# A change to a kernel

A Trainium2 kernel in Tile. Each change is traced through the code before it is run; then its result is given, and at the end why.

## The inputs

From the reference program:

~~~python
D_MODEL = 1024
BATCH = 1
SEQ = 1024
DEPTH = 1
HEAD_DIM = 64
SWA_Q_HEADS = 8
SWA_KV_HEADS = 2
SWA_GROUP = SWA_Q_HEADS // SWA_KV_HEADS
WINDOW = 128
FOX_HEADS = 4
MLA_HEADS = 4
MLA_Q_RANK = 256
MLA_KV_RANK = 128
MLA_NOPE_DIM = 64
MLA_ROPE_DIM = 32
MLA_V_DIM = 64
ROPE_THETA = 10000.0
REL_BUCKETS = 32
REL_MAX_DIST = 128
D_FF = 2816
CONV_WIDTH = 3
Q_BLOCK = 128
EPS = 1e-6
NEG_INF = -1e30
SWA_WIDTH = SWA_Q_HEADS * HEAD_DIM
FOX_WIDTH = FOX_HEADS * HEAD_DIM
MLA_WIDTH = MLA_HEADS * MLA_V_DIM
MIX_WIDTH = SWA_WIDTH + FOX_WIDTH + MLA_WIDTH
SWA_COLS = (SWA_Q_HEADS + 2 * SWA_KV_HEADS) * HEAD_DIM
FOX_COLS = 3 * FOX_HEADS * HEAD_DIM + FOX_HEADS
MLA_COLS = MLA_Q_RANK + MLA_KV_RANK + MLA_ROPE_DIM
IN_COLS = SWA_COLS + FOX_COLS + MLA_COLS
MLA_QK_DIM = MLA_NOPE_DIM + MLA_ROPE_DIM
kernel_name = "hymba_swa_fox_mla_convffn_trunk"
_drawn_inputs = setup_inputs
def setup_inputs(seed: int = 0) -> dict:
    key = jax.random.key(seed)
    ks = jax.random.split(key, 20)
    L, D = DEPTH, D_MODEL
    f32 = jnp.float32
    def nrm(k, shape, scale):
        return jax.random.normal(k, shape, f32) * scale
    def gain(k, shape):
        return 1.0 + 0.05 * jax.random.normal(k, shape, f32)
    return {
        "x": jax.random.normal(ks[0], (BATCH, SEQ, D), f32),
        "attn_pre_norm": gain(ks[1], (L, D)),
        "w_in": nrm(ks[2], (L, D, IN_COLS), D ** -0.5),
        "forget_bias": 2.0 + 0.5 * jax.random.normal(ks[3], (L, FOX_HEADS), f32),
        "swa_sinks": nrm(ks[4], (L, SWA_Q_HEADS), 0.5),
        "rel_bias": nrm(ks[5], (REL_BUCKETS, SWA_Q_HEADS), 0.5),
        "q_latent_norm": gain(ks[6], (L, MLA_Q_RANK)),
        "w_uq": nrm(ks[7], (L, MLA_Q_RANK, MLA_HEADS * MLA_QK_DIM), MLA_Q_RANK ** -0.5),
        "kv_latent_norm": gain(ks[8], (L, MLA_KV_RANK)),
        "w_ukv": nrm(ks[9], (L, MLA_KV_RANK, MLA_HEADS * (MLA_NOPE_DIM + MLA_V_DIM)), MLA_KV_RANK ** -0.5),
        "group_norm": gain(ks[10], (L, MIX_WIDTH)),
        "w_out": nrm(ks[11], (L, MIX_WIDTH, D), MIX_WIDTH ** -0.5),
        "attn_post_norm": gain(ks[12], (L, D)),
        "ffn_pre_norm": gain(ks[13], (L, D)),
        "w_up": nrm(ks[14], (L, D, 2 * D_FF), D ** -0.5),
        "conv_w": nrm(ks[15], (L, CONV_WIDTH, 2 * D_FF), CONV_WIDTH ** -0.5),
        "conv_b": nrm(ks[16], (L, 2 * D_FF), 0.02),
        "w_down": nrm(ks[17], (L, D_FF, D), D_FF ** -0.5),
        "ffn_post_norm": gain(ks[18], (L, D)),
    }
def setup_inputs(seed=0):
    import zlib
    import numpy as np
    out = dict(_drawn_inputs(seed))
    spreads = {}
    factors = {'swa_sinks': 8.0, 'q_latent_norm': 2.715, 'conv_b': 3.423}
    for name, (base, spread) in spreads.items():
        noise = np.random.default_rng([zlib.crc32(name.encode()), seed]).standard_normal(out[name].shape)
        drawn = base * np.exp(spread * noise) if base else spread * noise
        out[name] = __import__('jax').numpy.asarray(drawn.astype(out[name].dtype))
    for name, factor in factors.items():
        out[name] = (out[name] * factor).astype(out[name].dtype)
    return out
~~~

## The kernel

This version passes the check below. Parts that the changes do not touch are left out, as marked.

~~~python
from contextlib import ExitStack
import numpy as np
import concourse.bass as bass
import concourse.tile as tile
from concourse import mybir
from concourse._compat import with_exitstack
F32 = mybir.dt.float32
F32R = mybir.dt.float32r
BF16 = mybir.dt.bfloat16
AF = mybir.ActivationFunctionType
ALU = mybir.AluOpType
AX = mybir.AxisListType
PSUM = bass.MemoryType.PSUM
DRAM = bass.MemoryType.DRAM
P = 128
SEQ = 1024
D = 1024
NT = SEQ // P
NK = D // P
DFF = 2816
NC2 = DFF // P
EPS = 1e-6
NEG = -1e30
FORDER = ("K1a K1b Q1a Q1b rope CAa CAb CKa CKb Csq CBa CBb Qsq Css Crb k0 k1 Qss v0 v1 v2 v3 KAa Qrb KAb q0 q1 q2 q3 "
          "VAa VAb A2a SV A1a A1b A0a A0b A3a A3b MB A2b")
NFILL = (1, 3, 5)
# ... lines 27 to 33 stand in the diff
ENG = {"cth": "V", "ctl": "G", "uph": "V", "upl": "V", "dnh": "A", "dnl": "G", "tgh": "V", "tgl": "V", "woh": "A",
# ... lines 35 to 66 stand in the diff
    V, A, G, T = nc.vector, nc.scalar, nc.gpsimd, nc.tensor
    cst = ctx.enter_context(tc.tile_pool(name="cst", bufs=1))
    slots = ctx.enter_context(tc.tile_pool(name="slots", bufs=SLOTS))
    small = ctx.enter_context(tc.tile_pool(name="small", bufs=6))
    dram = ctx.enter_context(tc.tile_pool(name="dram", bufs=1, space=DRAM))
    ps2 = ctx.enter_context(tc.tile_pool(name="ps2", bufs=2, space=PSUM))
    ps1 = ctx.enter_context(tc.tile_pool(name="ps1", bufs=2, space=PSUM))
    def E(k):
        return {"A": A, "V": V, "G": G}[ENG[k]]
    def scale_by(dst, src, s, eng):
        if eng is A:
            A.mul(dst, src, s)
        else:
            eng.tensor_scalar(out=dst, in0=src, scalar1=s, scalar2=None, op0=ALU.mult)
    def S(name, dt=F32, shape=(P, 1024), tag="s", bufs=None):
        return slots.tile(list(shape), dt, tag=tag, name=name, bufs=bufs)
    def sm(name, w, dt=F32):
        return small.tile([P, w], dt, tag=f"sm{w}", name=name)
    def bank(name, tag="mm", shape=(P, 512)):
        tag = TAGS.get(name, tag)
        return (ps2 if tag == "sc" else ps1).tile(list(shape), F32, tag=tag, name=name)
    def banks(name, shape=(P, 1024)):
        return ps2.tile(list(shape), F32, tag="sc", name=name)
    def load(dst, src):
        dst = dst.bitcast(F32) if dst.dtype == F32R else dst
        src = src.bitcast(F32) if src.dtype == F32R else src
        nc.sync.dma_start(out=dst, in_=src)
    def const(name, shape, src, dt=F32):
# ... lines 95 to 97 left out
    def blk(i, n=P):
        return slice(i * n, (i + 1) * n)
    def rstd(dst, ssq, n):
        w = ssq.shape[-1]
        v = sm("var", w)
        V.tensor_scalar(out=v, in0=ssq, scalar1=1.0 / n, scalar2=EPS, op0=ALU.mult, op1=ALU.add)
        G.tensor_tensor(out=dst, in0=v, in1=mhalf[:, 0:w], op=ALU.pow)
    def square_sum(dst, src):
        for c in range(dst.shape[-1]):
            s = src[:, blk(c, 512)] if dst.shape[-1] > 1 else src
            j = small.tile([P, 512], BF16, tag="junk", name="junk", bufs=1)
            A.activation(j[:, 0:s.shape[-1]], s, AF.Square, accum_out=dst[:, c:c + 1])
# ... lines 110 to 115 left out
        V.tensor_tensor(out=dst, in0=h[:, :, 0], in1=h[:, :, 1], op=ALU.add)
    def copy_hi(dst, src, eng):
        if eng is V:
            V.tensor_copy(dst, src)
        else:
            A.copy(dst, src)
    def sub(dst, x, hi, eng=None):
        (eng or G).tensor_tensor(out=dst, in0=x, in1=hi.bitcast(F32), op=ALU.subtract)
    def mm3(ps, lh, ll, rh, rl, start, stop):
        T.matmul(ps, lhsT=lh, rhs=rh, start=start, stop=False)
        T.matmul(ps, lhsT=lh, rhs=rl, start=False, stop=False)
        T.matmul(ps, lhsT=ll, rhs=rh, start=False, stop=stop)
    KF0, QF0, CKV, CQ, KF1, QF1, KA, VA, QA = 0, 1, 2, 3, 5, 6, 7, 8, 9
    TG = 292
    wkeys = []
    ctile = {"K1": KF1, "Q1": QF1, "CK": CKV, "CA": CQ, "CB": CQ + 1, "KA": KA, "VA": VA}
    ctile.update({f"A{j}": QA + j for j in range(4)})
    for i in (KF0, QF0):
        wkeys.append((("ct", i), a["wqk"][i], 1024))
    for j in range(4):
        wkeys.append((("tg", j), a["wtg"][j], 2 * TG))
    forder = FORDER.split()
    for s in forder:
        if s[:2] in ctile and s[2] == "a":
            wkeys.append((("ct", ctile[s[:2]]), a["wqk"][ctile[s[:2]]], 1024))
        elif s == "k0":
            wkeys.append((("ukv", 0), a["w_ukv"], 512))
        elif s == "q0":
# ... lines 144 to 153 stand in the diff
    def w_ahead(ld, sp):
        while wpos[0] < min(ld, len(wkeys)):
            key, src, n = wkeys[wpos[0]]
            wpos[0] += 1
            wraw[key] = S("wraw")
            load(wraw[key][:, 0:n], src)
        while wpos[1] < min(sp, len(wkeys)):
            key, src, n = wkeys[wpos[1]]
            wpos[1] += 1
            raw = wraw.pop(key)[:, 0:n]
            hi, lo = S("wh", F32R), S("wl", F32R)
            if key[0] == "wo":
                scale_by(raw, raw, g_grp[:, key[1]:key[1] + 1], E("wog"))
            e = key[0] if key[0] in ("up", "dn", "tg", "wo") else "ct"
            copy_hi(hi[:, 0:n], raw, E(e + "h"))
            sub(lo[:, 0:n], raw, hi[:, 0:n], E(e + "l"))
            wsp[key] = (hi, lo)
    def W(key, ld=LD, sp=SP):
        j = windex[key]
        w_ahead(j + ld, j + sp)
        return wsp[key]
    pp = const("pp", [P, 27], a["pp"])
    g_pre, g_ql, g_kvl, g_grp, g_ffn = (pp[:, 0:8], pp[:, 8:10], pp[:, 10:11], pp[:, 11:19], pp[:, 19:27])
    mhalf = cst.tile([P, 8], F32, name="mhalf")
    V.memset(mhalf, -0.5)
    warm = cst.tile([P, 8], F32, name="warm")
# ... lines 180 to 187 stand in the diff
    hTh = [S(f"hTh{k}", F32R) for k in range(NK)]
    hTl = [S(f"hTl{k}", F32R) for k in range(NK)]
    R = S("R")
    def xT_load(c, k, n):
        raw = S("xTraw", F32, (P, 2, 512))
        load(raw[:, 0:n], a["xT"][:, k:k + n, blk(c, 512)])
        return [raw[:, j] for j in range(n)]
    def xT_split(c, k, raw):
        cs = blk(c, 512)
        A.activation(hTh[k][:, cs], raw, AF.Identity, scale=g_pre[:, k:k + 1])
        V.scalar_tensor_tensor(out=hTl[k][:, cs], in0=raw, scalar=g_pre[:, k:k + 1], in1=hTh[k][:, cs].bitcast(F32),
                               op0=ALU.mult, op1=ALU.subtract)
    def x_load(c):
        xts = [S("xt") for tt in range(4)]
        for tt in range(4):
# ... lines 203 to 211 left out
        ps = bank("bps", "tp")
        for tt in range(4):
# ... lines 214 to 217 left out
    def ct_mm(ps, i, c):
        wh, wl = W(("ct", i))
        cs = blk(c, 512)
# ... lines 221 to 223 left out
    def ct_evac(ps, i, c):
        if c == 0:
            ctmp[i] = S(f"ct{i}")
        if i in (QF0, QF1) or i >= QA:
            V.scalar_tensor_tensor(out=ctmp[i][:, blk(c, 512)], in0=ps, scalar=0.125, in1=R[:, blk(c, 512)],
                                   op0=ALU.mult, op1=ALU.mult)
        else:
            V.tensor_tensor(out=ctmp[i][:, blk(c, 512)], in0=ps, in1=R[:, blk(c, 512)], op=ALU.mult)
        if c == 1 and i not in (VA, CKV, CQ, CQ + 1):
            load(cd[i], ctmp[i])
    cd = dram.tile([13, P, SEQ], F32, name="cd")
    vfd = dram.tile([NT, P, 256], F32, name="vfd")
    mvd = dram.tile([NT, P, 256], F32, name="mvd")
    mqd = dram.tile([4, P, SEQ], F32, name="mqd")
    mkd = dram.tile([2, P, SEQ], F32, name="mkd")
    krd = dram.tile([64, SEQ], F32, name="krd")
    fqd = dram.tile([4, 4, SEQ], F32, name="fqd")
    fkd = dram.tile([4, 4, SEQ], F32, name="fkd")
# ... lines 242 to 247 stand in the diff
    for j in range(2):
        wsp[wkeys[j][0]] = w0[j][1:]
    wpos[0] = wpos[1] = 2
    def w0_load(j, c):
        load(w0[j][0][:, blk(c, 512)], wkeys[j][1][:, blk(c, 512)])
    def w0_split(j, c):
        raw, hi, lo = [w[:, blk(c, 512)] for w in w0[j]]
        copy_hi(hi, raw, V)
        sub(lo, raw, hi)
    w0_load(0, 0)
    raws = xT_load(0, 0, 1)
    w0_load(1, 0)
    raws += xT_load(0, 1, 1) + xT_load(0, 2, 2)
# ... lines 261 to 266 left out
    fb, sink = vecs[:, 0:4], vecs[:, 4:12]
# ... lines 268 to 271 left out
    with tc.manual_schedule(engines={A.engine, V.engine, G.engine}):
        for c in range(2):
            for k in range(NK):
# ... lines 275 to 279 left out
                for j, ps in enumerate((pk, pq)):
                    _, wh, wl = w0[j]
# ... lines 282 to 285 left out
    def tg_mm(ps, t):
        w = [W(("tg", j), 1, 1) for j in range(4)]
        for k in range(NK):
            wh, wl = w[k // 2]
            cs = blk(k % 2, TG)
# ... lines 291 to 294 left out
        ps = bank("pstg")
# ... lines 296 to 299 left out
        V.tensor_tensor(out=Z[:, :, t], in0=vt[:, 256:260], in1=fb, op=ALU.add)
# ... lines 301 to 317 left out
    def bias_line():
        rb = sm("rb", 8)
# ... lines 320 to 323 left out
        load(ml[0:8, 0:384], a["mline"])
        ps = bank("bps", "tp")
        T.matmul(ps[0:8, 0:384], lhsT=rb[0:32], rhs=ol[0:32, 0:384], start=True, stop=True)
        V.tensor_tensor(out=ml[0:8, 0:384], in0=ps[0:8, 0:384], in1=ml[0:8, 0:384], op=ALU.add)
# ... lines 328 to 334 stand in the diff
    identb = const("identb", [P, P], a["identb"], BF16)
    maskb = const("maskb", [P, P], a["maskb"], BF16)
    nsink = cst.tile([P, 8], F32, name="nsink")
    tc.keep_in_program_order(V.tensor_scalar(out=nsink, in0=sink, scalar1=-1.0, scalar2=None, op0=ALU.mult))
# ... lines 339 to 342 left out
    def forget():
        z = Z.rearrange("p h t -> p (h t)")
        e = sm("fe", 32)
        V.scalar_tensor_tensor(out=e, in0=z, scalar=-1.0, in1=z, op0=ALU.mult, op1=ALU.min)
        A.activation(e, e, AF.Exp)
        A.activation(e, e, AF.Ln, bias=ones[:, 0:1])
        lf = sm("flf", 32)
        V.scalar_tensor_tensor(out=lf, in0=z, scalar=0.0, in1=e, op0=ALU.min, op1=ALU.subtract)
# ... lines 351 to 356 left out
        ps = bank("fps", "tp")
# ... lines 358 to 367 left out
    def rope_k():
        cs = S("ropecs")
# ... lines 370 to 373 left out
        tmp = S("krt")
        t1, t2 = kr[:, :, 0:16], kr[:, :, 16:32]
# ... lines 376 to 382 left out
        for c in range(2):
            tp = bank("tpk", "tp")
# ... lines 385 to 391 left out
    def lat_split(j, c):
        cs = blk(c, 512)
# ... lines 394 to 397 left out
        V.scalar_tensor_tensor(out=lat[j][1][:, cs], in0=ctmp[j][:, cs], scalar=g, in1=lat[j][0][:, cs].bitcast(F32),
                               op0=ALU.mult, op1=ALU.subtract)
    def lat_sq(js):
        sq = [S("lsq") for j in js]
# ... lines 402 to 406 left out
    def lat_ssq(js):
        x = 0 if js[0] == CKV else 1
        sq = lat["sq", js[0]]
        ps = bank("psl", "tp")
# ... lines 411 to 415 left out
    def lat_rb(x):
# ... lines 417 to 419 left out
        for c in range(2):
            cs = blk(c, 512)
# ... lines 422 to 434 left out
    def mla_v(t2):
        wh, wl = W(("ukv", 0))
        ps = bank("psmv")
# ... lines 438 to 441 left out
        for j in range(2):
            A.mul(vt[:, j], ps[:, blk(j, 256)], rlat[:, 0, 2 * t2 + j:2 * t2 + j + 1])
        load(mvd[2 * t2:2 * t2 + 2].rearrange("j p c -> p j c"), vt)
    def mla_q(h):
        wh, wl = W(("uq", 0))
        qt = S("mqt")
        for c in range(2):
            ps = bank("psmq")
            for j in range(2):
                ws = slice(j * 512 + h * P, j * 512 + (h + 1) * P)
                mm3(ps, wh[:, ws], wl[:, ws], lat[CQ + j][0][:, blk(c, 512)], lat[CQ + j][1][:, blk(c, 512)], j == 0, j == 1)
            V.tensor_tensor(out=qt[:, blk(c, 512)], in0=ps, in1=rbl[1][:, blk(c, 512)], op=ALU.mult)
        load(mqd[h], qt)
    def dup(src, name):
        t = S(name)
# ... lines 457 to 467 stand in the diff
        if h % 2 == 0:
            vr = S("vr", F32, (P, NT, P))
            load(vr, src[:, :, 64 * h:64 * h + 128].rearrange("t p c -> p t c"))
            for e in range(2):
                v = S("v", F32R, (P, NT, P))
                es = blk(e, 64)
                copy_hi(v[:, :, 0:64], vr[:, :, es], E("vh"))
                sub(v[:, :, 64:128], vr[:, :, es], v[:, :, 0:64], E("vl"))
                vals[key, h + e] = v
        return vals[key, h]
    def fox_prep(h):
        rows = blk(h % 2, 64)
        el = E(f"fl{h}")
        kraw = dup(cd[(KF0, KF1)[h // 2], rows, :], "fkr")
        qraw = dup(cd[(QF0, QF1)[h // 2], rows, :], "fqr")
        kk, kl = S("fk", F32R), S("fkl", F32R)
# ... lines 484 to 491 left out
        heads["f", h] = dict(passes=[(q2, 128, kk), (qf, 68, kl)], v=values("f", h, vfd),
                             k=h // 2, e=h % 2, d=8 + h)
    def mla_prep(h):
# ... lines 495 to 499 left out
        copy_hi(kh, kraw, E("mk"))
        sub(kl, kraw, kh, E("ml"))
        qh, ql = S("mqh", F32R), S("mql", F32R)
        copy_hi(qh, qraw, E("mq"))
        sub(ql, qraw, qh, E("ml"))
        heads["m", h] = dict(passes=[(qh, 128, kh), (ql, 128, kh), (qh, 128, kl)], v=values("m", h, mvd),
# ... lines 506 to 514 stand in the diff
        return pt
    def add_halves(dst, src, e):
        es, xs = blk(e, 64), blk(1 - e, 64)
        t = small.tile([P, 256], F32, tag="ot", name="ot", bufs=2)
        tv = t if len(src.shape) == 2 else t.rearrange("p (a b) -> p a b", b=P)
        copy_hi(tv[es], src[xs], E("ah"))
        V.tensor_tensor(out=dst[es], in0=src[es], in1=tv[es], op=ALU.add)
    def dense_A(hd, pr):
        passes = hd["passes"]
        res = []
        sc = None
        for ii in range(2):
            i = 2 * pr + ii
# ... lines 528 to 533 left out
            elif n == 640:
                off = 128
            c0 = 0
            while c0 < n:
                c1 = min(n, (off + c0) // 512 * 512 + 512 - off)
                for x, (ql, rows, kl) in enumerate(passes):
                    T.matmul(sc[:, off + c0:off + c1], lhsT=ql[0:rows, blk(i)], rhs=kl[0:rows, c0:c1],
                             start=x == 0, stop=x == len(passes) - 1)
                    if c1 == n and x == 0:
                        T.matmul(sc[:, off + n - P:off + n], lhsT=identb, rhs=maskb, start=False, stop=False)
                c0 = c1
            s = sc[:, off:off + n]
# ... lines 546 to 552 stand in the diff
    def dense_B(hd, pr, pp_):
        acc = bank("accd")
        for jp in range(pr + 1):
            tp = bank("tpd", "tp")
            d = int(jp == pr)
            for jj in range(2):
                j = 2 * jp + jj
                for ii in range(2):
# ... lines 561 to 572 stand in the diff
    bias = [None, None]
    def make_bias():
        base = bd[0:1, 0:1]
        for g in range(2):
            bias[g] = S(f"bias{g}", F32, (P, 4, 256))
            load(bias[g], bass.AP(tensor=base.tensor, offset=base.offset + 4 * g * 384 + 127,
                                  ap=[[8 * 384 - 1, P], [384, 4], [1, 256]]))
    va = []
    def swa_values():
        va.extend(S(f"va{g}", F32R, (P, NT, P)) for g in range(2))
        for c in range(2):
            tp = bank("tpv", "tp", (P, 4, P))
            for tt in range(4):
                T.transpose(tp[:, tt], ctmp[VA][:, blk(4 * c + tt)], ident)
            for g in range(2):
                ts_ = blk(c, 4)
                src = tp[:, :, blk(g, 64)]
# ... lines 590 to 592 left out
    def swa_keys():
        for g in range(2):
            raw = dup(cd[KA, blk(g, 64), :], "skr")
            kk, kl = S("sk", F32R), S("skl", F32R)
# ... lines 597 to 601 left out
    def swa_q(n):
        raw = S("sqr", F32, (P, 8, P))
        src = cd[QA:QA + 4].rearrange("j (e r) c -> r (j e) c", e=2)[:, :, blk(n)]
        load(raw[0:64], src)
        load(raw[64:128], src)
        q = S("sq", F32R, (P, 8, P))
        copy_hi(q, raw, E("sq"))
        for g in range(2):
            rows, cols = blk(1 - g, 64), blk(g, 4)
            sub(q[rows, cols], raw[rows, cols], q[rows, cols], E("sql"))
        swq[n] = q
    def swa_A(n, g):
        kk, kl = swk[g]
        q = swq[n]
        sc = banks("scs", (P, 4, 256))
        k0 = 0 if n else 128
        ks = slice((n - 1) * P + k0, (n + 1) * P)
# ... lines 619 to 625 stand in the diff
        V.tensor_reduce(out=mx, in_=p[:, :, k0:], axis=AX.X, op=ALU.max, negate=True)
        V.tensor_tensor(out=nm, in0=mx, in1=nsink[:, gs], op=ALU.min)
        V.tensor_tensor(out=es, in0=sink[:, gs], in1=nm, op=ALU.add)
        A.activation(es, es, AF.Exp)
        for h in range(4):
            A.activation(p[:, h, k0:], p[:, h, k0:], AF.Exp, bias=nm[:, h:h + 1],
                         accum_out=den[:, n, 4 * g + h:4 * g + h + 1])
        V.tensor_tensor(out=den[:, n, gs], in0=den[:, n, gs], in1=es, op=ALU.add)
        return p
    def swa_B(n, g, p, oA):
        acc = bank("accs", "mm", (P, 4, P))
        ws = (0, 1) if n else (1,)
        for w in ws:
            tp = bank("tps", "tp")
            for h in range(4):
# ... lines 641 to 647 stand in the diff
    rga = cst.tile([P, NT], F32, name="rga")
    def mixed1(t, part, oA=None):
        on = S("on", F32, (P, 512))
        hs = blk(part, 8)
        rd = sm("rden", 8)
        V.reciprocal(rd, den[:, t, hs])
        tp = bank("tpo", "tp")
        for j in range(4):
            T.transpose(tp[:, blk(j)], oA[:, j] if part == 0 else oBC[t // 2][:, j, blk(t % 2)], ident)
        V.tensor_tensor(out=on.rearrange("p (h c) -> p h c", c=64), in0=tp.rearrange("p (h c) -> p h c", c=64),
                        in1=rd.rearrange("p (h o) -> p h o", o=1).broadcast_to([P, 8, 64]), op=ALU.mult)
        gs = (slice(0, 512),) if part == 0 else (slice(0, 256), slice(256, 512))
        sq = sm("gsq", len(gs))
        for j, g in enumerate(gs):
# ... lines 662 to 671 left out
    def mixed2(t, part):
        on = tokT[t, part]
        o = S("ohl", F32R, (P, 2, 4, P))
        tp = bank("tpo2", "tp")
# ... lines 676 to 685 left out
    def out_proj(t, part):
        wo = [W(("wo", 4 * part + k), 1, 1) for k in range(4)]
        o = tokT[t, part]
        first = t not in zt
# ... lines 690 to 692 left out
        for hf in range(2):
            hs = blk(hf, 512)
# ... lines 695 to 701 left out
            elif first:
                copy_hi(z[:, hs], ps, E("z"))
            else:
                V.tensor_tensor(out=z[:, hs], in0=ps, in1=z[:, hs], op=ALU.add)
    def post(t):
        z = zt.pop(t)
        xt = xr.pop(t)
        sq, r = sm("zsq", 1), sm("zr", 1)
        square_sum2(sq, [z])
        rstd(r, sq, D)
        V.scalar_tensor_tensor(out=z, in0=z, scalar=r, in1=env["gpost"], op0=ALU.mult, op1=ALU.mult)
        (V if t >= NT - 2 else E("pa")).tensor_tensor(out=z, in0=z, in1=xt, op=ALU.add)
        load(x2d[blk(t), :], z)
        sq2, r2 = sm("zsq", 1), sm("zr", 1)
        square_sum2(sq2, [z])
# ... lines 717 to 773 stand in the diff
        ct_evac(ps, i, c)
        if CKV <= i < KF1:
            lat_split(i, c)
    fsteps = {"rope": (0.9, rope_k), "Csq": (0, step(lat_sq, (CKV,))), "Css": (1.7, step(lat_ssq, (CKV,))),
              "Qsq": (0, step(lat_sq, (CQ, CQ + 1))), "Qss": (1.7, step(lat_ssq, (CQ, CQ + 1))),
              "Crb": (1.2, step(lat_rb, 0)), "Qrb": (1.2, step(lat_rb, 1)), "SV": (0.9, swa_values),
              "MB": (0.1, make_bias)}
    for j in range(4):
        fsteps[f"v{j}"] = (0.7, step(mla_v, j))
        fsteps[f"q{j}"] = (2.6, step(mla_q, j))
        fsteps[f"k{j}"] = (1.3, step(mla_k, j))
    for s, i in ctile.items():
# ... lines 786 to 801 left out
    for key, prep in (("f", fox_prep), ("m", mla_prep)):
# ... lines 803 to 828 left out
    def get_gpost():
        env["gpost"] = S("gpost")
        load(env["gpost"], a["post"][0:1, :].broadcast_to([P, D]))
    def swa_b(n, g):
        if n not in oA:
            oA[n] = S("oA", F32, (P, 4, P))
        swa_B(n, g, P_.pop((n, g)), oA[n])
    def swa_a(n, g):
        P_[n, g] = swa_A(n, g)
    last = units[-NL:]
# ... lines 839 to 844 stand in the diff
        steps[f"U{j}"] = step(unit, *last[j])
    per = {"Q": swa_q, "A0": lambda n: swa_a(n, 0), "A1": lambda n: swa_a(n, 1), "B0": lambda n: swa_b(n, 0),
           "B1": lambda n: swa_b(n, 1), "M10": lambda n: mixed1(n, 0, oA.pop(n)), "M11": lambda n: mixed1(n, 1),
           "M20": lambda n: mixed2(n, 0), "M21": lambda n: mixed2(n, 1), "O1": lambda n: out_proj(n, 1),
           "O0": lambda n: out_proj(n, 0), "P": post, "X": x_again}
    seq = [(at, f) for s, at in ABS.items() for f in [steps[s]]]
    for s, at in REL.items():
        seq += [(n + at, step(per[s], n)) for n in range(1 if s == "Q" else 0, NT)]
    seq.sort(key=lambda x: x[0])
    for j, (key, h, pr) in enumerate(units[:-NL]):
        if pr == PH[j // 4]:
            prep_next()
        unit(key, h, pr)
        budget[0] += RH[j // 4] * (1.2 + 1.3 * pr)
        if budget[0] > 0:
            run_fill(cost=budget)
# ... lines 861 to 913 stand in the diff
    c["triu"] = np.triu(np.ones((P, P), np.float32))
    import ml_dtypes
    c["identb"] = np.eye(P, dtype=np.float32).astype(ml_dtypes.bfloat16)
    c["maskb"] = np.where(np.arange(P)[None, :] > np.arange(P)[:, None], NEG, 0.0).astype(ml_dtypes.bfloat16)
# ... lines 918 to 942 left out
def layouts(i):
# ... lines 944 to 961 left out
    cw = np.concatenate([f["conv_w"][0], f["conv_b"]], axis=0)
# ... lines 963 to 983 left out
~~~

## The check

Each version is built for the chip and then run in the instruction-level simulator with its race detector on. The run must end, and the outputs must be finite and agree with the reference within bounds. A version can fail by a data race, a semaphore race, a deadlock, NaN or inf, wrong values, a read of memory that it has not written, or a refusal by the build. The simulator fills memory that was never written with NaN and refuses most reads of bytes that still belong to an earlier tile. Tile gives a tile its slot at its first write; tiles of one tag take their slots in the order in which the code first writes them, while other ready work may be reordered; a deadlock over slots is found when the kernel is built. The race detector takes semaphore waits and drains, with what follows from them, as order. Queue order serves between TensorE's matmuls and transposes, except in the row-tile case below; on another engine it does not order a compute instruction's write after an earlier compute instruction's read, whatever the distance. It also counts as data races, when nothing orders them, two engines on one PSUM bank and 32-partition quadrant, reads included; two matmuls from different row tiles of one tiling mode into one bank and quadrant; and two Pool instructions in which different Q7 cores both read or both write the same 16 partitions, the cores being counted from each operand's start partition. A wait on an engine's compute instruction covers its earlier compute instructions. Most reads of SBUF or PSUM bytes last written under another tensor's name are refused, padding included.

## Change 1, to the kernel above

~~~diff
--- before.py
+++ after.py
@@ -27,7 +27,7 @@
 RH = (1.002, 1.147, 1.241, 1.2, 1.96, 0.699)
 PH = (1, 2, 2, 0, 1, 2)
 LD, SP = 4, 2
-SLOTS = 43
+SLOTS = 41
 TAGS = {"tpd": "tp", "tps": "tp", "accd": "mm", "accs": "mm", "tpo": "sc", "tpo2": "tp", "tph": "tp", "pso": "mm",
         "psl": "tp", "bps": "tp", "psct": "mm", "psmk": "mm", "psmv": "tp", "psmq": "mm", "tpv": "tp", "bps2": "tp",
         "tpk": "tp"}
@@ -35,32 +35,22 @@
        "wol": "G", "wog": "G", "fk": "V", "fq": "A", "fl0": "G", "fl1": "G", "fl2": "G", "fl3": "G", "mk": "A",
        "mq": "V", "ml": "G", "vh": "V", "vl": "V", "pth": "A", "ah": "A", "sk": "V", "skl": "G", "sq": "V",
        "sql": "G", "m2": "A", "z": "A", "pm": "V", "pa": "G", "guh": "A", "m1": "G", "lat": "A", "kc": "V"}
-NF = 4
+NF = 6
 NL = 8
-GROUPS = (3,) * 6 + (4,)
-PRE = (0, NC2, 1, NC2 + 1, 2)[:NF]
+CHUNKS = (2, 3, 3)
+NS = sum(CHUNKS)
+GROUPS = ((16, 17, 18), (19, 20, 21))
+PRE = (0, NC2, 1, NC2 + 1, 2, NC2 + 2)[:NF]
+NP = NF // 2
+PB = 6
 ABS = {"PN": -3.91, "U0": -3.427, "keys": -7.788, "w0": -4.979, "U1": -3.23, "w1": -3.623, "U2": -2.305,
        "w2": -2.806, "gpost": -2.965, "U3": -1.233, "w3": -0.594, "q0": -1.659, "w4": 0.013, "w5": 1.081,
        "w6": 1.144, "w7": 1.978, "U4": -1.137, "U5": -0.206, "U6": 0.041, "U7": 0.919, "DB": 1.772, "H00": 7.856,
        "F00": 10.308, "H01": 8.644, "F01": 10.708, "H02": 8.81, "F02": 11.089, "H03": 8.98, "F03": 11.447,
        "H10": 11.264, "H11": 11.311, "H12": 11.375, "H13": 11.394, "F10": 11.547, "F11": 11.631, "F12": 11.969,
-       "F13": 12.11}
+       "F13": 12.11, "T0": 11.41, "T1": 11.42, "F04": 11.5, "F05": 11.52, "F14": 12.2, "F15": 12.3}
 REL = {"Q": -0.965, "A0": 0.595, "A1": 0.092, "M10": 2.221, "B0": 1.243, "M11": 0.739, "O1": 2.446, "B1": 1.525,
        "M20": 2.627, "M21": 1.902, "O0": 2.761, "P": 3.706, "X": 1.747}
-def fsteps2():
-    s = []
-    i0 = 0
-    for n in GROUPS:
-        i1 = i0 + n
-        for i in range(i0 + 1, i1):
-            s += [("up", (i,)), ("up", (NC2 + i,))]
-        if i1 < NC2:
-            s.append(("up", (i1,)))
-        s.append(("dn", tuple(range(i0, i1))))
-        if i1 < NC2:
-            s.append(("up", (NC2 + i1,)))
-        i0 = i1
-    return s
 @with_exitstack
 def trunk_kernel(ctx: ExitStack, tc: tile.TileContext, a: dict, out: bass.AP):
     nc = tc.nc
@@ -144,10 +134,8 @@
             wkeys.append((("uq", 0), a["w_uq"], 1024))
     for k in (4, 5, 6, 7, 0, 1, 2, 3):
         wkeys.append((("wo", k), a["w_out"][k], 1024))
-    wkeys.append((("up", 0), a["w_up"][0], 1024))
-    wkeys.append((("up", NC2), a["w_up"][NC2], 1024))
-    for key, i in fsteps2():
-        wkeys += [((key, j), a["w_up" if key == "up" else "w_down"][j], 1024) for j in i]
+    for i in PRE:
+        wkeys.append((("up", i), a["w_up"][i], 1024))
     windex = {k[0]: j for j, k in enumerate(wkeys)}
     wraw, wsp = {}, {}
     wpos = [0, 0]
@@ -180,8 +168,6 @@
     A.copy(warm, mhalf)
     ones = cst.tile([P, P], F32, name="ones")
     V.memset(ones, 1.0)
-    ptb = [cst.tile([P, 2, 5 * P], F32R, name=f"pt{j}") for j in range(2)]
-    npt = [0]
     rst = cst.tile([P, NT], F32, name="rst")
     den = cst.tile([P, NT, 16], F32, name="den")
     ident = cst.tile([P, P], F32, name="ident")
@@ -242,6 +228,7 @@
     bd0 = dram.tile([8, 384], F32, name="bd0")
     bd = dram.tile([P, 8 * 384], F32, name="bd")
     x2d = dram.tile([SEQ, D], F32, name="x2d")
+    gd = dram.tile([NC2, P, SEQ], F32, name="gd")
     def step(f, *x):
         return lambda: f(*x)
     w0 = [(S("wraw"), S("wh", F32R), S("wl", F32R)) for j in range(2)]
@@ -328,7 +315,7 @@
         load(bd0, ml[0:8, 0:384])
         flat = bd0.rearrange("h u -> (h u)").rearrange("(o n) -> o n", o=1)
         for j in range(4):
-            t = S("bl", F32, (P, 768), tag="p", bufs=4)
+            t = S("bl", F32, (P, 768), tag="p", bufs=PB)
             load(t, flat[:, blk(j, 768)].broadcast_to([P, 768]))
             load(bd[:, blk(j, 768)], t)
     bias_line()
@@ -457,11 +444,6 @@
         load(t[0:64, :], src)
         load(t[64:128, :], src)
         return t
-    z0 = S("z0")
-    V.memset(z0[:, 0:P], 0.0)
-    for t in ptb:
-        for x in range(2):
-            V.tensor_copy(t[:, x, 0:P], z0[:, 0:P])
     heads = {}
     vals = {}
     def values(key, h, src):
@@ -506,9 +488,8 @@
                              k=2 + h // 2, e=h % 2, d=12 + h)
     oBC = {}
     def pt_evac(tp, b0=0):
-        pt = ptb[npt[0] % 2]
-        npt[0] += 1
-        cs = slice(P + b0 * P, 5 * P)
+        pt = S("pt", F32R, (P, 2, 512), tag="pt", bufs=2)
+        cs = slice(b0 * P, 4 * P)
         with tc.high_priority(100):
             copy_hi(pt[:, 0, cs], tp[:, b0 * P:], E("pth"))
             sub(pt[:, 1, cs], tp[:, b0 * P:], pt[:, 0, cs], V)
@@ -546,7 +527,7 @@
             nm = sm("nm", 1)
             with tc.high_priority(100):
                 V.tensor_reduce(out=nm, in_=s, axis=AX.X, op=ALU.max, negate=True)
-            p = S("pd", tag="p", bufs=4)
+            p = S("pd", tag="p", bufs=PB)
             A.activation(p[:, 0:n], s, AF.Exp, bias=nm, accum_out=den[:, i, hd["d"]:hd["d"] + 1])
             res.append(p)
         return res
@@ -561,12 +542,15 @@
                     if j <= 2 * pr + ii:
                         T.transpose(tp[:, blk(2 * jj + ii + (d if jj == 0 else 0))], pp_[ii][:, blk(j)], ident)
             pt = pt_evac(tp, d)
-            for jj in range(2):
-                j = 2 * jp + jj
+            ops = [(2 * jp, slice(d * P, (2 + d) * P), slice(0, 256)), (2 * jp + 1, slice((2 + d) * P, 512), slice(d * P, 256))]
+            if d and pr:
+                ops = ops[::-1]
+            elif d:
+                ops = [(0, slice(P, 2 * P), slice(0, P)), (0, slice(2 * P, 3 * P), slice(P, 256)), ops[1]]
+            for o, (j, bs, cs) in enumerate(ops):
                 for x in range(2):
-                    b = pt[:, x].rearrange("p (b c) -> p b c", c=P)
-                    T.matmul(acc[:, 0:256], lhsT=hd["v"][:, j], rhs=b[:, 0::4] if d and jj else b[:, 1 + 2 * jj + d:3 + 2 * jj + d],
-                             start=j == 0 and x == 0, stop=j == 2 * pr + 1 and x == 1)
+                    T.matmul(acc[:, cs], lhsT=hd["v"][:, j], rhs=pt[:, x, bs], start=j == 0 and x == 0,
+                             stop=d == 1 and x == 1 and (o == len(ops) - 1 or (o == 0 and not pr)))
         if pr not in oBC:
             oBC[pr] = S(f"oBC{pr}", F32, (P, 4, 256))
         add_halves(oBC[pr][:, hd["k"]], acc[:, 0:256], hd["e"])
@@ -619,7 +603,7 @@
         for h in range(4):
             T.matmul(sc[:, h, k0:], lhsT=q[:, 4 * g + h], rhs=kk[:, ks], start=True, stop=False)
             T.matmul(sc[:, h, k0:], lhsT=q[:, 4 * g + h], rhs=kl[:, ks], start=False, stop=True)
-        p = S("ps", F32, (P, 4, 256), tag="p", bufs=4)
+        p = S("ps", F32, (P, 4, 256), tag="p", bufs=PB)
         V.tensor_tensor(out=p[:, :, k0:], in0=sc[:, :, k0:], in1=bias[g][:, :, k0:], op=ALU.add)
         mx, nm, es = sm("mx4", 4), sm("nm4", 4), sm("es4", 4)
         gs = blk(g, 4)
@@ -641,7 +625,7 @@
                 T.transpose(tp[:, blk(h)], p[:, h, blk(w)], ident)
             pt = pt_evac(tp)
             for x in range(2):
-                T.matmul(acc, lhsT=va[g][:, n - 1 + w], rhs=pt[:, x, P:], start=w == ws[0] and x == 0, stop=w == 1 and x == 1)
+                T.matmul(acc, lhsT=va[g][:, n - 1 + w], rhs=pt[:, x], start=w == ws[0] and x == 0, stop=w == 1 and x == 1)
         for e in range(2):
             add_halves(oA[:, blk(g, 2)], acc[:, e::2], e)
     tokT = {}
@@ -717,57 +701,144 @@
         rstd(r2, sq2, D)
         scale_by(z, z, r2, E("pm"))
         h2z[t] = z
-    h2h, h2l = {}, {}
+    h2h, h2l, h2r = {}, {}, {}
     def h2_T(c, ks=range(NK // 2)):
         for k2 in ks:
             hi, lo = S("h2h", F32R, (P, 2, 512)), S("h2l", F32R, (P, 2, 512))
             h2h[c, k2], h2l[c, k2] = hi, lo
+            if c == 1:
+                h2r[c, k2] = S("h2r", F32, (P, 2, 512))
             for kk in range(2):
                 k = 2 * k2 + kk
                 tp = bank("tph", "tp")
                 for tt in range(4):
                     T.transpose(tp[:, blk(tt)], h2z[4 * c + tt][:, blk(k)], ident)
                 g = g_ffn[:, k:k + 1]
-                A.activation(hi[:, kk], tp, AF.Identity, scale=g)
-                V.scalar_tensor_tensor(out=lo[:, kk], in0=tp, scalar=g, in1=hi[:, kk].bitcast(F32),
-                                       op0=ALU.mult, op1=ALU.subtract)
+                A.activation(hi[:, kk] if c == 0 else h2r[c, k2][:, kk], tp, AF.Identity, scale=g)
+                if c == 0:
+                    V.scalar_tensor_tensor(out=lo[:, kk], in0=tp, scalar=g, in1=hi[:, kk].bitcast(F32),
+                                           op0=ALU.mult, op1=ALU.subtract)
+            if c == 1:
+                A.copy(hi, h2r[c, k2])
+                sub(lo, h2r[c, k2], hi, V)
+            else:
+                h2r[c, k2] = S("h2r", F32, (P, 2, 512))
+                G.tensor_tensor(out=h2r[c, k2], in0=hi.bitcast(F32), in1=lo.bitcast(F32), op=ALU.add)
     cw = const("cw", [P, 2 * NC2, 4], a["cw"])
-    gu, ut = {}, {}
-    edge = cst.tile([P, 2 * NC2, 2], F32, name="edge")
+    ct2 = {}
     def up(i, c, alt=False):
         wh, wl = W(("up", i))
         ps = bank("psv") if alt else banks("psu", (P, 512))
         for k in range(NK):
             mm3(ps, wh[:, blk(k)], wl[:, blk(k)], h2h[c, k // 2][:, k % 2], h2l[c, k // 2][:, k % 2], k == 0, k == NK - 1)
         if c == 0:
-            ut[i] = S("u")
-        u = ut[i]
-        w = cw[:, i]
-        b0 = 512 * c
-        A.activation(u[:, b0:b0 + 512], ps, AF.Identity, bias=w[:, 3:4], scale=w[:, 2:3])
-        for d in (1, 2):
-            V.scalar_tensor_tensor(out=u[:, b0 + d:b0 + 512], in0=ps[:, 0:512 - d], scalar=w[:, 2 - d:3 - d],
-                                   in1=u[:, b0 + d:b0 + 512], op0=ALU.mult, op1=ALU.add)
-        if c == 0:
-            V.tensor_copy(edge[:, i], ps[:, 510:512])
-        else:
-            for d in (1, 2):
-                V.scalar_tensor_tensor(out=u[:, 512:512 + d], in0=edge[:, i, 2 - d:2], scalar=w[:, 2 - d:3 - d],
-                                       in1=u[:, 512:512 + d], op0=ALU.mult, op1=ALU.add)
-        halves = i % NC2 == NC2 - 1
-        if c == 0 and not halves:
-            return
-        cs = blk(c, 512) if halves else slice(0, 1024)
-        if i < NC2:
-            A.activation(u[:, cs], u[:, cs], AF.Gelu_apprx_tanh)
-        else:
-            if i - NC2 not in gu:
-                gu[i - NC2] = (S("guh", F32R), S("gul", F32R))
-            gt = ut[i - NC2]
-            hi, lo = gu[i - NC2]
-            V.tensor_tensor(out=u[:, cs], in0=gt[:, cs], in1=u[:, cs], op=ALU.mult)
-            copy_hi(hi[:, cs], u[:, cs], E("guh"))
-            sub(lo[:, cs], u[:, cs], hi[:, cs], V if halves else G)
+            ct2[i] = S("C", tag="p", bufs=PB)
+        A.copy(ct2[i][:, blk(c, 512)], ps)
+        if c == 1 and i >= NC2:
+            for _, f in conv_gate(i - NC2, "s"):
+                f()
+    def conv_gate(j, tag="p"):
+        us = {}
+        def ident_(i):
+            us[i] = S("u", tag=tag, bufs=PB if tag == "p" else None)
+            A.activation(us[i], ct2[i], AF.Identity, bias=cw[:, i, 3:4], scale=cw[:, i, 2:3])
+        def tap(i, d):
+            V.scalar_tensor_tensor(out=us[i][:, d:], in0=ct2[i][:, 0:SEQ - d], scalar=cw[:, i, 2 - d:3 - d], in1=us[i][:, d:],
+                                   op0=ALU.mult, op1=ALU.add)
+            if d == 2:
+                del ct2[i]
+        def gate():
+            A.activation(us[j], us[j], AF.Gelu_apprx_tanh)
+        def prod():
+            u = us[NC2 + j]
+            V.tensor_tensor(out=u, in0=us[j], in1=u, op=ALU.mult)
+            load(gd[j], u)
+        up_ = NC2 + j
+        return [(6.35, lambda: ident_(j)), (6.6, lambda: tap(j, 1)), (7.45, lambda: tap(j, 2)), (7.5, lambda: ident_(up_)),
+                (8.2, gate), (8.45, lambda: tap(up_, 1)), (11.45, lambda: tap(up_, 2)), (12.45, prod)]
+    def tt(eng, out_, x, y, op):
+        eng.tensor_tensor(out=out_, in0=x, in1=y, op=op)
+    hB = {}
+    def h2_forms(k2):
+        pairs = {"B11": (0, k2), "B12": (1, k2), "B21": (0, k2 + 2), "B22": (1, k2 + 2)}
+        for n, key in pairs.items():
+            hB[n, k2] = (h2h[key], h2l[key])
+        b11, b12, b21, b22 = (h2r.pop(pairs[n]) for n in ("B11", "B12", "B21", "B22"))
+        t1 = S("hf", F32, (P, 2, 512))
+        tt(V, t1, b12, b11, ALU.subtract)
+        tt(V, b12, b22, b12, ALU.subtract)
+        tt(V, b22, b12, b11, ALU.add)
+        tt(G, b21, b21, b22, ALU.subtract)
+        for n, x in (("T2", b22), ("T1", t1), ("T3", b12), ("T4", b21)):
+            hi, lo = S("hTf", F32R, (P, 2, 512)), S("hTf", F32R, (P, 2, 512))
+            A.copy(hi, x)
+            sub(lo, x, hi, V)
+            hB[n, k2] = (hi, lo)
+    FA = {"P1": "A11", "P2": "A12", "P3": "S4", "P4": "A22", "P5": "S1", "P6": "S2", "P7": "S3"}
+    FB = {"P1": "B11", "P2": "B21", "P3": "B22", "P4": "T4", "P5": "T1", "P6": "T2", "P7": "T3"}
+    LO, HI = slice(0, 512), slice(512, 1024)
+    def split(x, eng=None):
+        f = S("wf", F32R, (P, 2, 512))
+        A.copy(f[:, 0], x)
+        sub(f[:, 1], x, f[:, 0], eng or V)
+        return f
+    def up_pair(j, at):
+        it = []
+        e, f, ps = {}, {}, {}
+        def raws():
+            e["g"], e["u"] = S("wraw"), S("wraw")
+            load(e["g"], a["w_up"][j])
+            load(e["u"], a["w_up"][NC2 + j])
+        def q(n):
+            return {"A11": e["g"][:, LO], "A12": e["g"][:, HI], "A21": e["u"][:, LO], "A22": e["u"][:, HI]}[n]
+        def s13(n):
+            if "t" not in e:
+                e["t"] = S("sf")
+            if n == "S1":
+                tt(G, e["t"][:, LO], q("A21"), q("A22"), ALU.add)
+            else:
+                tt(G, e["t"][:, HI], q("A11"), q("A21"), ALU.subtract)
+        def form(n):
+            x = {"S1": lambda: e["t"][:, LO], "S3": lambda: e["t"][:, HI], "S2": lambda: q("A21"),
+                 "S4": lambda: q("A12")}.get(n, lambda: q(n))()
+            f[n] = split(x)
+        it += [(-10.9, raws), (-4.6, step(s13, "S1")), (-4.1, step(s13, "S3")),
+               (-3.55, lambda: tt(G, q("A21"), e["t"][:, LO], q("A11"), ALU.subtract)),
+               (-0.6, lambda: tt(G, q("A12"), q("A12"), q("A21"), ALU.subtract))]
+        for n, tm in (("A11", -3.7), ("A12", -2.7), ("S2", -1.7), ("S1", -0.7), ("S3", 0.3), ("S4", 1.3), ("A22", 2.3)):
+            it.append((tm, step(form, n)))
+        def prod(n):
+            if n == "P6":
+                e["xz"] = banks("xz")
+            ps[n] = {"P1": lambda: bank("p1", "mm"), "P2": lambda: bank("p2", "tp"), "P6": lambda: e["xz"][:, LO],
+                     "P5": lambda: e["xz"][:, HI], "P7": lambda: bank("p7", "mm"), "P3": lambda: bank("p3", "tp"),
+                     "P4": lambda: banks("p4", (P, 512))}[n]()
+            fa = f.pop(FA[n])
+            for k in range(4):
+                hi, lw = hB[FB[n], k // 2]
+                mm3(ps[n], fa[:, 0, blk(k)], fa[:, 1, blk(k)], hi[:, k % 2], lw[:, k % 2], k == 0, k == 3)
+        for x, n in enumerate(("P1", "P2", "P6", "P5", "P7", "P3", "P4")):
+            it.append((x, step(prod, n)))
+        def s1():
+            e["s"] = S("sq1", tag="pt", bufs=2)
+            A.copy(e["s"][:, LO], ps["P1"])
+        def c11():
+            ct2[j] = S("C", tag="p", bufs=PB)
+            tt(V, ct2[j][:, LO], ps["P2"], e["s"][:, LO], ALU.add)
+        def s5():
+            e["q"] = S("sq2", tag="pt", bufs=2)
+            A.copy(e["q"][:, LO], ps["P5"])
+        def rest():
+            s, q_ = e["s"], e["q"]
+            ct2[NC2 + j] = S("C", tag="p", bufs=PB)
+            tt(V, q_[:, HI], ps["P7"], s[:, HI], ALU.add)
+            tt(G, s[:, HI], s[:, HI], q_[:, LO], ALU.add)
+            tt(G, ct2[NC2 + j][:, HI], q_[:, HI], q_[:, LO], ALU.add)
+        it += [(1.1, s1), (2.1, c11), (3.1, lambda: tt(V, e["s"][:, HI], ps["P6"], e["s"][:, LO], ALU.add)), (4.1, s5),
+               (5.1, rest), (6.1, lambda: tt(V, ct2[j][:, HI], ps["P3"], e["s"][:, HI], ALU.add)),
+               (7.1, lambda: tt(V, ct2[NC2 + j][:, LO], ps["P4"], e["q"][:, HI], ALU.add))]
+        it += conv_gate(j)
+        return [(at + tm, fn) for tm, fn in it]
     def fill_ct(i, c):
         ps = bank("psct")
         ct_mm(ps, i, c)
@@ -839,6 +910,8 @@
     steps = {"keys": swa_keys, "q0": step(swa_q, 0), "gpost": get_gpost, "PN": prep_next, "DB": lambda: dense_B(*pend[0]),
              **{f"H{c}{k}": step(h2_T, c, (k,)) for c in range(2) for k in range(NK // 2)},
              **{f"F{c}{j}": step(up, i, c, j % 2 == 1 and c == 1) for c in range(2) for j, i in enumerate(PRE)}}
+    for k in range(2):
+        steps[f"T{k}"] = step(h2_forms, k)
     for j in range(8):
         steps[f"w{j}"] = step(w_ahead, wo_i + min(8, j + 3), wo_i + j + 1)
     for j in range(NL):
@@ -861,53 +934,169 @@
     run_fill()
     for _, f in seq:
         f()
-    yacc = {}
-    def up_tile(i):
-        up(i, 0)
-        up(i, 1)
-    def down(grp, first, final):
-        w = [W(("dn", i)) for i in grp]
-        if final:
-            gff = S("gff")
-            load(gff, a["post"][1:2, :].broadcast_to([P, D]))
+    items = []
+    for j in range(NP, NC2):
+        items += up_pair(j, 7 * (j - NP))
+    tau = 7.0 * (NC2 - NP)
+    yacc, touched = {}, set()
+    dorder = ("P1", "P2", "P6", "P5", "P3", "P7", "P4")
+    def acc_of(n, t):
+        key, hf = {"P2": (t, 0), "P3": (t, 1), "P4": (t + 4, 0), "P7": (t + 4, 1), "P1": (("a", t), 0),
+                   "P6": (("a", t), 1), "P5": (("b", t // 2), t % 2)}[n]
+        if key not in yacc:
+            yacc[key] = S("y")
+        return yacc[key][:, blk(hf, 512)]
+    nb = [0]
+    def next_bank():
+        nb[0] += 1
+        r = nb[0] % 3
+        return bank("dm", "mm") if r == 0 else bank("dt", "tp") if r == 1 else banks("ds", (P, 512))
+    def dn_chunk(pairs, at):
+        n = len(pairs)
+        raw, tmp, forms, ps, it = {}, {}, {}, {}, []
+        def raws(p):
+            raw[p] = [S("draw") for x in range(4)]
+            for x, src in enumerate((gd[p], a["w_down"][p], gd[NS + p], a["w_down"][NS + p])):
+                load(raw[p][x], src)
+        def q(p, m):
+            g1, w1, g2, w2 = raw[p]
+            return {"A11": g1[:, LO], "A21": g1[:, HI], "A12": g2[:, LO], "A22": g2[:, HI], "B11": w1[:, LO],
+                    "B12": w1[:, HI], "B21": w2[:, LO], "B22": w2[:, HI]}[m]
+        def sums(p, m):
+            if p not in tmp:
+                tmp[p] = S("sf", tag="p", bufs=PB), S("sf", tag="p", bufs=PB)
+            ts, tb = tmp[p]
+            if m == "S1":
+                tt(G, ts[:, LO], q(p, "A21"), q(p, "A22"), ALU.add)
+            elif m == "T1":
+                tt(G, tb[:, LO], q(p, "B12"), q(p, "B11"), ALU.subtract)
+            elif m == "S2":
+                tt(G, ts[:, HI], ts[:, LO], q(p, "A11"), ALU.subtract)
+            elif m == "T2":
+                tt(G, tb[:, HI], q(p, "B22"), tb[:, LO], ALU.subtract)
+            elif m == "S4":
+                tt(G, q(p, "A12"), q(p, "A12"), ts[:, HI], ALU.subtract)
+            elif m == "T4":
+                tt(G, q(p, "B21"), q(p, "B21"), tb[:, HI], ALU.subtract)
+            elif m == "S3":
+                tt(G, q(p, "A21"), q(p, "A11"), q(p, "A21"), ALU.subtract)
+            elif m == "T3":
+                tt(G, q(p, "B12"), q(p, "B22"), q(p, "B12"), ALU.subtract)
+        def form(p, m, side):
+            x = {"S1": lambda: tmp[p][0][:, LO], "S2": lambda: tmp[p][0][:, HI], "T1": lambda: tmp[p][1][:, LO],
+                 "T2": lambda: tmp[p][1][:, HI], "S3": lambda: q(p, "A21"), "S4": lambda: q(p, "A12"),
+                 "T3": lambda: q(p, "B12"), "T4": lambda: q(p, "B21")}.get(m, lambda: q(p, m))()
+            forms[p, m] = split(x)
+        def prod(name, t):
+            ps[t] = next_bank()
+            for x, p in enumerate(pairs):
+                fa, fb = forms[p, FA[name]], forms[p, FB[name]]
+                mm3(ps[t], fa[:, 0, blk(t)], fa[:, 1, blk(t)], fb[:, 0], fb[:, 1], x == 0, x == n - 1)
+        def take(name, t):
+            y = acc_of(name, t)
+            if (name, t) not in touched:
+                touched.add((name, t))
+                A.copy(y, ps[t])
+            else:
+                tt(V, y, ps[t], y, ALU.add)
+        for e, p in enumerate(pairs):
+            it.append((-5 + 0.7 * e, step(raws, p)))
+        order = [(p, m) for p in pairs for m in ("S1", "T1", "S2", "T2")]
+        for x, (p, m) in enumerate(order):
+            it.append((-3.2 + 0.55 * x, step(sums, p, m)))
+        late = [(p, "S4") for p in pairs] + [(p, m) for p in pairs for m in ("S3", "T3")] + [(p, "T4") for p in pairs]
+        for x, (p, m) in enumerate(late):
+            it.append((n + 0.8 + 0.6 * x, step(sums, p, m)))
+        for x, name in enumerate(dorder):
+            t0 = x * n
+            for e, p in enumerate(pairs):
+                for s_, m in enumerate((FA[name], FB[name])):
+                    it.append((t0 - n - 0.6 + (2 * e + s_) / 2, step(form, p, m, s_)))
+            for t in range(4):
+                it.append((t0 + t * n / 4, step(prod, name, t)))
+                it.append((t0 + (t + 1) * n / 4 + 0.1, step(take, name, t)))
+        return [(at + tm, fn) for tm, fn in it], 7 * n
+    p0 = 0
+    for n in CHUNKS:
+        it, d = dn_chunk(tuple(range(p0, p0 + n)), tau)
+        items += it
+        p0 += n
+        tau += d
+    def combine(t):
+        ac = {k: acc_of(k, t) for k in dorder}
+        return [lambda: tt(V, ac["P2"], ac["P2"], ac["P1"], ALU.add), lambda: tt(G, ac["P6"], ac["P6"], ac["P1"], ALU.add),
+                lambda: tt(V, ac["P1"], ac["P6"], ac["P5"], ALU.add), lambda: tt(V, ac["P3"], ac["P3"], ac["P1"], ALU.add),
+                lambda: tt(G, ac["P6"], ac["P6"], ac["P7"], ALU.add), lambda: tt(V, ac["P7"], ac["P6"], ac["P5"], ALU.add),
+                lambda: tt(V, ac["P4"], ac["P4"], ac["P6"], ALU.add)]
+    gffs = []
+    def get_gff():
+        gffs.append(S("gff"))
+        load(gffs[0], a["post"][1:2, :].broadcast_to([P, D]))
+    def final(t):
+        y, gff = yacc[t], gffs[0]
+        xt = S("x2r")
+        load(xt, x2d[blk(t), :])
+        sq = sm("ysq2", 2)
+        for c in range(2):
+            hs = blk(c, 512)
+            square_sum(sq[:, c:c + 1], y[:, hs])
+            (V if t == NT - 1 and c else G).tensor_tensor(out=y[:, hs], in0=y[:, hs], in1=gff[:, hs], op=ALU.mult)
+        s_, r = sm("zs", 1), sm("zr", 1)
+        V.tensor_reduce(out=s_, in_=sq, axis=AX.X, op=ALU.add)
+        rstd(r, s_, D)
+        for hf in range(2):
+            hs = blk(hf, 512)
+            V.scalar_tensor_tensor(out=y[:, hs], in0=y[:, hs], scalar=r, in1=xt[:, hs], op0=ALU.mult, op1=ALU.add)
+            if t == NT - 1:
+                load(out[0, blk(t), hs], y[:, hs])
+        if t < NT - 1:
+            load(out[0, blk(t), :], y)
+    def dn_group(tiles, at, last):
+        n = len(tiles)
+        raw, fg, fw, ps, it = {}, {}, {}, {}, []
+        def raws(i):
+            raw[i] = S("draw"), S("draw")
+            load(raw[i][0], gd[i])
+            load(raw[i][1], a["w_down"][i])
+        def form(i, x):
+            hi, lo = S("gf", F32R), S("gf", F32R)
+            A.copy(hi, raw[i][x])
+            sub(lo, raw[i][x], hi, V)
+            (fw if x else fg)[i] = hi, lo
+        def prod(t, c):
+            ps[t, c] = next_bank()
+            for x, i in enumerate(tiles):
+                mm3(ps[t, c], fg[i][0][:, blk(t)], fg[i][1][:, blk(t)], fw[i][0][:, blk(c, 512)], fw[i][1][:, blk(c, 512)],
+                    x == 0, x == n - 1)
+        def take(t, c):
+            y = yacc[t][:, blk(c, 512)]
+            tt(V, y, ps[t, c], y, ALU.add)
+            if last and c == 1:
+                final(t)
+        for e, i in enumerate(tiles):
+            it.append((-6 + 0.5 * e, step(raws, i)))
+            for x in range(2):
+                it.append((-4.5 + e * 1.4 + 0.7 * x, step(form, i, x)))
         for t in range(NT):
-            ends = (512, 768, 1024) if final and t == NT - 1 else (512, 1024)
-            if first:
-                yacc[t] = S(f"y{t}")
-            y = yacc[t]
-            if final:
-                sq = sm(f"ysq{len(ends)}", len(ends))
-                xt = S("x2r")
-                load(xt, x2d[blk(t), :])
-            for c, e in enumerate(ends):
-                hs = slice(ends[c - 1] if c else 0, e)
-                ps = bank("psd", "mm" if c % 2 else "tp")[:, 0:hs.stop - hs.start]
-                for x, i in enumerate(grp):
-                    mm3(ps, gu[i][0][:, blk(t)], gu[i][1][:, blk(t)], w[x][0][:, hs], w[x][1][:, hs],
-                        x == 0, x == len(grp) - 1)
-                if first:
-                    A.copy(y[:, hs], ps)
-                else:
-                    V.tensor_tensor(out=y[:, hs], in0=ps, in1=y[:, hs], op=ALU.add)
-                if final:
-                    square_sum(sq[:, c:c + 1], y[:, hs])
-                    (V if t == NT - 1 and c else G).tensor_tensor(out=y[:, hs], in0=y[:, hs], in1=gff[:, hs], op=ALU.mult)
-            if final:
-                s, r = sm("zs", 1), sm("zr", 1)
-                V.tensor_reduce(out=s, in_=sq, axis=AX.X, op=ALU.add)
-                rstd(r, s, D)
-                for hf in range(2):
-                    hs = blk(hf, 512)
-                    V.scalar_tensor_tensor(out=y[:, hs], in0=y[:, hs], scalar=r, in1=xt[:, hs], op0=ALU.mult, op1=ALU.add)
-                    if t == NT - 1:
-                        load(out[0, blk(t), hs], y[:, hs])
-                if t < NT - 1:
-                    load(out[0, blk(t), :], y)
-    for key, i in fsteps2():
-        if key == "dn":
-            down(i, i[0] == 0, i[-1] == NC2 - 1)
-        elif i[0] not in PRE:
-            up_tile(i[0])
+            for c in range(2):
+                t0 = (2 * t + c) * n / 4
+                it.append((t0, step(prod, t, c)))
+                it.append((t0 + n / 4 + 0.1, step(take, t, c)))
+        return [(at + tm, fn) for tm, fn in it], 4 * n
+    t_plain = tau
+    for g, tiles in enumerate(GROUPS):
+        it, d = dn_group(tiles, tau, g == len(GROUPS) - 1)
+        items += it
+        tau += d
+    def combine_step(t, x):
+        combine(t)[x]()
+    for x in range(28):
+        items.append((t_plain + 0.9 + 0.35 * x, step(combine_step, x // 7, x % 7)))
+    items.append((t_plain + 4, get_gff))
+    items.sort(key=lambda x: x[0])
+    with tc.manual_schedule(engines={A.engine, V.engine, G.engine, T.engine}):
+        for _, f in items:
+            f()
 def constants():
     c = {}
     c["ident"] = np.eye(P, dtype=np.float32)
~~~

### Trace

1. Hunks, in order.
 - Constants: `SLOTS` 43→41, `NF` 6, `CHUNKS=(2,3,3)`, `NS`=8, `PB=6`, `NP`=3, new steps `T0`,`T1`,`F04`,`F05`,`F14`,`F15`.
 - `wkeys` ends at the six `PRE` up weights.
 - `ptb`, `npt`, `z0` go; tag "pt" (bufs 2) comes. `gd` is a new DRAM tile.
 - Tag "p" goes from 4 to 6 slots (`bl`, `pd`, `ps`, `C`, `u`, `sf`).
 - `dense_B`, `swa_B`: new slices of `pt`.
 - `h2_T`: extra `h2r`; `up`: `C` tiles and `conv_gate`.
 - `h2_forms`, `up_pair`: seven-product multiply, tags s, p, pt, PSUM mm/tp/sc.
 - Tail: `dn_chunk`, `combine`, `dn_group`, all under `manual_schedule` for A, V, G, T.

2. Space. The s tag falls by 8 KiB, p rises by 8, pt adds 2×4 KiB, `ptb` (2×5 KiB) and `edge` go. The net is a fall, so this closes.

3. `dense_B`. With d=1 the transposes write blocks 1, 2, 3 of `tp`, and `pt_evac(tp, 1)` fills `pt` columns 128:512. The ops read 128:384 and 384:512, all written. With pr=0, the second `start` (columns 128:256) clears the bank's bits, but columns 0:128 already have both their matmuls; the Trainium skill's PSUM page says `first_mm` clears bits, not data. With pr>0 the reversed order ends on columns 0:256 with `stop`. Correct.

4. Algebra in `up_pair`. A21 becomes `t[LO]-A11`=S2 at -3.55, after S3 read A21 at -4.1. A12 becomes A12-S2=S4 at -0.6, after form A12 at -2.7. In `h2_forms`, b12=B22-B12=T3, b22=T3+B11=T2, b21=B21-T2, the negated T4, so C21=U3+P4, as `ct2[NC2+j][:, LO]` adds. C12=P3+U2+P5 and C22=U3+P5 also hold. The Pool operands here are all SBUF, and each VectorE add takes one PSUM input. No fault.

5. Banks. `xz` is two banks: P6 in LO, P5 in HI. V reads P6 while PE writes P5 in the other bank. sc takes 2×2 banks, mm 2, tp 2: eight.

6. s slots around `T1` (11.42). By then `F02` has split four `PRE` pairs (8 slots) and loaded two raws. The h2 halves hold 16, `hTf` grows to 16, and b21 is still live at the last pair: 16+16+8+2+1=43 against 41. Does this deadlock? `F11` and `F13` write no new s tile in their matmuls; they use `bank("psv")`, tag mm, and weights already split, with `F03` before `F13`. This part is not printed inside a manual schedule, so that ready work can run ahead and free four weight slots, giving 39. Then `F04`'s and `F05`'s splits fit within 41. It closes, provided such work is reordered.

7. s slots in the steady `up_pair` phase: 12 h2 tiles, 16 `hTf`, at most 4 raws, 1 `sf`, 4 `wf`: 37 of 41. Tag pt: `sq1` lives 1.1 to 6.1 and `sq2` 4.1 to 7.1, two slots. Closes.

8. p slots in the steady phase, times relative to a pair's start. `C_g` (ct2[j]) is first written at 2.1, last read by `tap(j, 2)` at 7.45. `C_u` is written at 5.1, last read at 11.45. `u_g` is written at 6.35 and `u_u` at 7.5; both are held to `prod` at 12.45. With period 7, time 5.1 of one pair is 12.1 of the previous: two C plus two u, four of six. Fits.

9. Does the junction with the first chunk fit? The last pair is j=21 at 7·(21-3)=126. `tau = 7.0 * (NC2 - NP)`=133, so chunk time 0 is pair time 7. `sums` takes `S("sf", tag="p", bufs=PB)` twice per pair: for n=2, four p tiles ts0, tb0, ts1, tb1. Their first writes are at -3.2+0.55x for x=0, 1, 4, 5, that is pair times 3.8, 4.35, 6.0 and 6.55.

10. The p tag by hand, in pair time of j=21:
 - 3.8: j=20 still holds C_u, u_g, u_u (to 4.45, 5.45, 5.45); j=21 holds C_g; ts0 makes 5.
 - 4.35: tb0 makes 6. 4.45: j=20's C_u goes, 5.
 - 5.1: j=21's C_u, 6. 5.45: j=20's `prod` frees two after its store, 4.
 - 6.0: ts1, 5. 6.35: u_g, 6.
 - 6.55: tb1 is a seventh. Pool waits for C_g, freed by V's `tap(j, 2)` at 7.45. V reaches that: `tap(j, 1)` needs the `ident_` already issued, the add at 7.1 needs P4 from time 6, and the forms between read unaltered raws. tb1 then takes C_g's slot.
 - 7.5: `ident_(up_)` on ScalarE first writes u_u. Live: ts0, tb0, ts1, tb1, C_u, u_g. All six are full.

11. Can any of the six be freed before u_u is written?
 - C_u is freed only after `tap(up_, 2)`, which reads and writes u_u.
 - u_g is freed only after `prod`, which multiplies it by u_u.
 - ts0 and ts1 feed `form(p, "S1", ...)` for P5 at 3n-n-0.6=3.4 and later in chunk time, pair time 10.4 and later. `split` begins with `A.copy(f[:, 0], x)`, on ScalarE.
 - tb0 and tb1 feed the T1 forms beside them, on ScalarE too, and `T4` on Pool at 6.4 and 7.0 chunk time.
 Those ScalarE copies come after `ident_(up_)` at 7.5 in the sorted `items`.

12. Could ScalarE do the S1 form first? `with tc.manual_schedule(engines={A.engine, V.engine, G.engine, T.engine})` fixes the order of these engines to the order of issue. So ScalarE stands at the write of u_u, waiting for a slot whose release needs ScalarE itself later. That is a cycle at every timing; the first-write order within the tag does not help, since all earlier p tiles already hold slots.

13. Remaining places. In `dn_chunk`, A12 is overwritten by S4 at n+0.8, after its P2 form (at most n-1.1). S3 and T3 finish before P7's forms (n=3: 8.6 against 11.4), and T4 before P4's (10.4 against 14.4). A three-pair chunk takes six p tiles, exactly `PB`, and earlier ones are gone by then. `combine` yields P1+P2, U4+P3, U3+P5 and P4+U3: right values. `dn_group` covers tiles 16 to 21.

14. Weighing. The arithmetic, PSUM use and space hold. Step 6 is a possible stall that reordering of ready work relieves. Step 10 is certain once the four engines keep program order: seven p tiles are needed with six slots, and every release lies behind the blocked ScalarE instruction. The forecast is a deadlock over the slots of tag "p", found when the kernel is built.

Verdict before the run: it deadlocks (chance of passing: 10 in 100).

### Result

The version deadlocked.

~~~text
DeadlockException: Deadlock detected!
Tile u_8878 (needed by I-8879, InstActivation from kernel.py::744) is waiting for a slot of tag 'p' of pool 'slots' (bufs=6); all of that tag's slots are held by C_8825, sf_8785, sf_8786, sf_8851, sf_8852, u_8855.
If the tiles on a line above must be live at the same time, raise bufs= for their tag or give some of them another tag.
  line 1169, in kernel: with tile.TileContext(nc, schedule_with_timeline_sim=True) as tc:
~~~

## Trying a fix

Steps 10 to 12 found this: u_8878 is `u_u`, C_8825 is `C_u`, u_8855 is `u_g`, and sf_8785, sf_8786, sf_8851, sf_8852 are ts0, tb0, ts1, tb1. One fewer "p" tile is needed; tag "pt" is idle once the last `sq1` retires.

~~~diff
--- before.py
+++ after.py
@@ -965,5 +965,6 @@
         def sums(p, m):
             if p not in tmp:
-                tmp[p] = S("sf", tag="p", bufs=PB), S("sf", tag="p", bufs=PB)
+                tg_, nb_ = ("pt", 2) if p == pairs[-1] else ("p", PB)
+                tmp[p] = S("sf", tag="p", bufs=PB), S("sf", tag=tg_, bufs=nb_)
             ts, tb = tmp[p]
             if m == "S1":
~~~

At 7.5 tag "p" holds ts0, tb0, ts1, `C_u`, `u_g` and `u_u`: six. tb1 waits only for `sq1`, last read on VectorE at 6.1, before tb1's write at 6.55, so no cycle remains. Three-pair chunks take five "p" slots and one "pt". Both slot sizes stay at 4 KiB, so space is unchanged. The remaining risk is a later fault in the tail, such as the s tag, counted near 40 of 41, or numerical error of the seven-product sums. Chance of passing: 77 in 100.

The patched version passed the check.

The pass confirms that one fewer "p" tile breaks the cycle, and that the tail fits 41 "s" slots as built; nothing was run on a chip. The patch cures the fault and keeps the whole change: at the junction tb1 takes the slot of `sq1` instead of that of `C_g`. "tag "pt" is idle once the last `sq1` retires" is false: `sq2` holds the other slot until 7.1.

## Why change 1 failed

A slot is granted at a tile's first write, and under `manual_schedule` a blocked write on a listed engine stops everything the region issues after it on that engine. So at each first write that finds no slot free, some holder of the tag must be releasable by work that does not stand behind that write. Before the change tag "p" served only `bl`, `pd` and `ps`, and the up and down tail ran outside a manual schedule with its `slots` tiles on tag "s".

On a chip. The build stops while the instructions are being ordered, so no program exists and nothing reaches a chip.

The trace in hindsight. Steps 9 to 12 decided it. Step 8 counted the steady phase correctly, but its "Fits" covers only `up_pair`.

Step 6 was left open: it rested on reordering of ready work, and the build's report names only tag "p". The patched version has the same `T1`, `F04` and `F05` lines with 41 slots, so its pass settles that doubt.

To carry over. When two phases under one manual schedule share a pool tag, count the live tiles at the junction in issue order. Where a first write finds no slot free, check that at least one holder's release does not depend on that write, either through later work on its engine or through another engine that waits for it.
